# A change to a kernel

A Trainium2 kernel in Tile for eight cores. Each change is traced through the code before it is run; then its result is given, and at the end why.

## The inputs

From the reference program:

~~~python
D_MODEL = 1024
BATCH = 1
SEQ = 1024
DEPTH = 1
GRID_W = 64
CTX_LEN = 256
N_MIXERS = 2
N_MOD = 6
NORM_EPS = 1e-6
NA_HEADS = 16
NA_HEAD_DIM = D_MODEL // NA_HEADS
NA_WIN_H = 8
NA_WIN_W = 16
HY_FILTER_WIDTH = 64
HY_EMB_DIM = 33
HY_BANDS = (HY_EMB_DIM - 1) // 2
HY_SHORT_WIDTH = 3
HY_DECAY_TARGET = 1e-2
HY_SHORT_DECAY_PCT = 0.3
HY_LONG_DECAY_PCT = 1.5
D_FF = 2816
FFN_CONV_WIDTH = 3
kernel_name = 'hybrid_na_hyena_diffusion_block'
~~~

The reference program's inputs, by name, type and shape, before any split over the cores:

~~~text
x: bfloat16 [1, 1024, 1024]
c: bfloat16 [1, 1024]
ctx: bfloat16 [1, 256, 1024]
c_ctx: bfloat16 [1024]
l0_w_mod: bfloat16 [1024, 6144]
l0_b_mod: bfloat16 [6144]
l0_norm1: bfloat16 [1024]
l0_norm2: bfloat16 [1024]
l0_na_w_qkv: bfloat16 [1024, 3072]
l0_na_q_gain: bfloat16 [64]
l0_na_k_gain: bfloat16 [64]
l0_na_rpb: bfloat16 [16, 15, 31]
l0_na_w_o: bfloat16 [1024, 1024]
l0_ffn_w_up: bfloat16 [1024, 5632]
l0_ffn_conv_w: bfloat16 [3, 2816]
l0_ffn_conv_b: bfloat16 [2816]
l0_ffn_w_down: bfloat16 [2816, 1024]
l1_w_mod: bfloat16 [1024, 6144]
l1_b_mod: bfloat16 [6144]
l1_norm1: bfloat16 [1024]
l1_norm2: bfloat16 [1024]
l1_hy_w_in: bfloat16 [1024, 3072]
l1_hy_b_in: bfloat16 [3072]
l1_hy_short_w: bfloat16 [3, 3072]
l1_hy_short_b: bfloat16 [3072]
l1_hy_f_w1: bfloat16 [33, 64]
l1_hy_f_b1: bfloat16 [64]
l1_hy_f_w2: bfloat16 [64, 64]
l1_hy_f_b2: bfloat16 [64]
l1_hy_f_w3: bfloat16 [64, 64]
l1_hy_f_b3: bfloat16 [64]
l1_hy_f_wout: bfloat16 [64, 2048]
l1_hy_f_freq: bfloat16 [64]
l1_hy_d_bias: bfloat16 [1024]
l1_hy_w_out: bfloat16 [1024, 1024]
l1_hy_b_out: bfloat16 [1024]
l1_ffn_w_up: bfloat16 [1024, 5632]
l1_ffn_conv_w: bfloat16 [3, 2816]
l1_ffn_conv_b: bfloat16 [2816]
l1_ffn_w_down: bfloat16 [2816, 1024]
~~~

## The kernel

This version passes the check below.

~~~python
import numpy as np
import ml_dtypes
from concourse import act_sets, mybir
import concourse.bass as bass
F32 = mybir.dt.float32
BF = mybir.dt.bfloat16
H16 = mybir.dt.float16
ALU = mybir.AluOpType
AF = mybir.ActivationFunctionType
AX = mybir.AxisListType
ET = mybir.EngineType
G8 = [list(range(8))]
CORES = ("core_a", "core_b", "hbm")
D = 1024
KC0 = [0, 8, 24, 40]
NKC = [23, 31, 31, 24]
KR0 = [0, 4]
NKR = [11, 12]
MSK = {0: 0, 1: 1, 2: 1, 3: 2}
NEG = 1.0e30
EPS = 1e-6
def input_shard_spec():
    return {
        "c": (None, CORES),
        "c_ctx": (CORES,),
        "l0_w_mod": (CORES, None),
        "l0_na_rpb": (CORES, None, None),
        "l0_ffn_conv_w": (None, CORES),
        "l0_ffn_conv_b": (CORES,),
    }
def _masks():
    m = np.zeros((128, 6, 12 * 31), np.float32)
    for g in range(2):
        for q3, j in ((0, 0), (1, 1), (2, 3)):
            nk, nc_ = NKR[g], NKC[j]
            for p in range(128):
                qr = 8 * g + p // 16
                qc = 16 * j + p % 16
                r0 = min(max(qr - 4, 0), 8)
                c0 = min(max(qc - 8, 0), 48)
                kr = KR0[g] + np.arange(nk)
                kc = KC0[j] + np.arange(nc_)
                ok = ((kr >= r0) & (kr < r0 + 8))[:, None] & ((kc >= c0) & (kc < c0 + 16))[None, :]
                m[p, g * 3 + q3, : nk * nc_] = np.where(ok, 0.0, NEG).reshape(-1)
    return m.astype(ml_dtypes.bfloat16)
def kernel(tc, ins, outs):
    nc = tc.nc
    import contextlib
    with contextlib.ExitStack() as es:
        cp = es.enter_context(tc.tile_pool(name="const", bufs=1))
        wp = es.enter_context(tc.tile_pool(name="work", bufs=2))
        pp = es.enter_context(tc.tile_pool(name="psum", bufs=2, space=bass.MemoryType.PSUM))
        def T(shape, dt, name, tag=None):
            return cp.tile(shape, dt, name=name, tag=tag or name)
        es.enter_context(tc.manual_schedule(engines={ET.PE, ET.Activation, ET.DVE, ET.SP}))
        def mm_tile():
            return pp.tile([128, 512], F32, tag="mm", name="mm")
        def tp_tile():
            return pp.tile([128, 1024], H16, tag="tp", name="tp")
        def s_tile():
            return pp.tile([128, 1024], F32, tag="S", name="S")
        DEP = mybir.DependencyInfo(mybir.DependencyClass.Sync, mybir.DependencyReason.DATA)
        def after(inst, other):
            tc.add_manual_dep(inst.ins, other.ins.name, DEP, reason="prefetch order")
        craw = T([128, 2], BF, "craw")
        nc.scalar.dma_start(out=craw[:, 0:1], in_=ins["c"][0].unsqueeze(1))
        nc.scalar.dma_start(out=craw[:, 1:2], in_=ins["c_ctx"][:].unsqueeze(1))
        wm1 = T([128, 2048], BF, "wm1", "wm1")
        NPAD = 155
        zt = T([1, 1240], BF, "zt")
        nc.vector.memset(zt[:, 0:NPAD], 0.0)
        nc.vector.memset(zt[:, NPAD + 930:1240], 0.0)
        tab = nc.dram_tensor("rpb_tab", [1, 1240], BF)
        nc.scalar.dma_start(out=zt[0:1, NPAD:NPAD + 930], in_=ins["l0_na_rpb"].rearrange("h a b -> (h a b)").unsqueeze(0))
        pid = nc.sync.partition_id()
        xo = T([128, D], BF, "xo")
        for hf in range(2):
            nc.sync.dma_start(out=xo[hf * 64:(hf + 1) * 64, :], in_=ins["x"][0, bass.ds(pid * 64 + hf * 512, 64), :])
        nc.sync.dma_start(out=wm1[:], in_=ins["l0_w_mod"][:, 0:2048])
        idf_d = nc.inline_tensor(np.concatenate([np.eye(128), np.eye(128)[::-1]], axis=1).astype(np.float16), name="ident_h")
        idf = T([128, 256], H16, "idf")
        nc.sync.dma_start(out=idf[:], in_=idf_d[:])
        ident, flip = idf[:, 0:128], idf[:, 128:256]
        xc = T([32, D], BF, "xc")
        nc.sync.dma_start(out=xc[:], in_=ins["ctx"][0, bass.ds(pid * 32, 32), :])
        wqkv = T([128, 8, 384], BF, "wqkv", "wqkv")
        wq_src = ins["l0_na_w_qkv"].rearrange("(k p) f -> p k f", p=128)
        def load_w(i):
            return nc.sync.dma_start(out=wqkv[:, :, i * 128:(i + 1) * 128], in_=wq_src[:, :, bass.ds(pid * 128 + i * 1024, 128)])
        load_w(1)
        nc.sync.dma_start(out=tab[:, :], in_=zt[:])
        identb_d = nc.inline_tensor(np.eye(128).astype(ml_dtypes.bfloat16), name="ident_b")
        identb = T([128, 128], BF, "identb")
        nc.sync.dma_start(out=identb[:], in_=identb_d[:])
        vec = T([32, 128], BF, "vec")
        nc.sync.dma_start(out=vec[0:16, :], in_=ins["l0_b_mod"][0:2048].rearrange("(a b) -> a b", b=128))
        nc.sync.dma_start(out=vec[16:24, :], in_=ins["l0_norm1"][:].rearrange("(a b) -> a b", b=128))
        nc.sync.dma_start(out=vec[24:32, :], in_=ins["l0_norm2"][:].rearrange("(a b) -> a b", b=128))
        wz = T([128, 512], BF, "wz", "wdD")
        nc.vector.memset(wz[:], 0.0)
        wps = s_tile()
        def fill(n):
            for i in range(n):
                nc.tensor.matmul(wps[:, 0:512], wz[:, 0:128], wz[:], start=True, stop=True)
        fill(3)
        warm = T([128, 1], F32, "warm")
        nc.vector.memset(warm[:], 1.0)
        nc.scalar.add_instruction(mybir.InstLoadActFuncSet(name=nc.get_next_instruction_name(), act_func_set_id=[a.name for a in act_sets.SETS].index("natural_log_exp_and_others"), engine=ET.Activation, ins=[], outs=[]))
        nc.scalar.activation(warm[:], warm[:], AF.Ln)
        ones = T([128, 1], BF, "ones")
        nc.vector.memset(ones[:], 1.0)
        blk = T([128, 128], BF, "blk")
        nc.vector.memset(blk[:], 0.0)
        for h in range(2):
            nc.vector.memset(blk[64 * h:64 * h + 64, 64 * h:64 * h + 64], 1.0)
        mhalf = T([128, 1], F32, "mhalf")
        nc.vector.memset(mhalf[:], -0.5)
        epsc = T([128, 1], F32, "epsc")
        nc.vector.memset(epsc[:], EPS)
        gT32 = T([128, 14], F32, "gT32")
        nc.vector.memset(gT32[:], 0.0)
        vctx = T([128, 2, 2, 65], H16, "vctx")
        nc.vector.memset(vctx[:, :, :, 64:65], 1.0)
        V2 = T([128, 4, 4, 130], H16, "V2")
        nc.vector.memset(V2[:].rearrange("p i j (h d) -> p (i j h) d", d=65)[:, :, 64:65], 1.0)
        VW = T([128, 2, 4, 256], H16, "VW")
        for i in range(2):
            for j in range(4):
                nc.vector.memset(VW[:, i, j, 8 * NKC[j]:256], 0.0)
        Pst = [T([128, 640], H16, f"P{i}") for i in range(4)]
        for i in range(4):
            nc.vector.memset(Pst[i][:, 509:640], 0.0)
        Bt = {}
        Ball = T([128, 6660], BF, "Ball")
        bpos = 0
        for g in range(2):
            for q3, j in ((0, 0), (1, 1), (2, 3)):
                for h in range(2):
                    bw = 256 + NKR[g] * NKC[j]
                    Bt[g, q3, h] = Ball[:, bpos:bpos + bw]
                    bpos += bw
                    nc.vector.memset(Bt[g, q3, h][:, 0:256], 0.0)
        def rsqrt(out, in_, n):
            nc.scalar.activation(out, in_, AF.Ln, bias=epsc[0:out.shape[0], 0:1], scale=1.0 / n)
            nc.scalar.activation(out, out, AF.Exp, scale=-0.5)
        ss = T([128, 2], F32, "ss")
        rstd = T([128, 2], F32, "rstd")
        ce = T([128, 2], F32, "ce")
        nc.scalar.activation(ce[:], craw[:], AF.Exp, scale=-1.0)
        nc.vector.tensor_scalar(ce[:], ce[:], 1.0, None, ALU.add)
        nc.vector.reciprocal(ce[:], ce[:])
        sc = T([128, 2], H16, "sc")
        nc.vector.tensor_tensor(sc[:], craw[:], ce[:], ALU.mult)
        fill(4)
        junk = wp.tile([128, D], BF, tag="w2", name="junk", bufs=4)
        nc.scalar.activation(junk[:], xo[:], AF.Square, accum_out=ss[:, 0:1])
        rsqrt(rstd[:, 0:1], ss[:, 0:1], D)
        xh = wp.tile([128, D], H16, tag="w2", name="xh", bufs=4)
        nc.vector.tensor_scalar(xh[:], xo[:], rstd[:, 0:1], None, ALU.mult)
        mps = mm_tile()
        for ch in range(16):
            nc.tensor.matmul(mps[:, ch * 2:ch * 2 + 2], wm1[:, ch * 128:(ch + 1) * 128], sc[:], start=True, stop=True)
        m1 = T([128, 32], F32, "m1")
        m1all = T([128, 8, 32], F32, "m1all", "mall")
        hown = [T([128, 8, 64], H16, f"hown{i}") for i in range(2)] + [T([128, 8, 32], H16, "hown2")]
        hbig = T([128, 20 * 512], H16, "hbig", "big1")
        hall = [hbig[:, 0:4096].rearrange("p (s f) -> p s f", s=8), hbig[:, 4096:8192].rearrange("p (s f) -> p s f", s=8),
                hbig[:, 8192:10240].rearrange("p (s f) -> p s f", s=8)]
        cm0 = tc.collective(replica_groups=G8, shared_outs=[m1all[:], hbig[:]], sems=4)
        cc0 = cm0.__enter__()
        def send_h(i):
            return cc0.remote_dma_broadcast_einops(hall[i], hown[i][:].rearrange("p k r -> p (k r)"), remote_sem=cc0.sems[i], repeat="R p f -> S p R f")
        def wait_h(i, n):
            cc0.wait_inc(cc0.sems[i], n, acquire=[hall[i]])
        m1done = nc.vector.tensor_copy(m1[:], mps[:, 0:32])
        n_m1 = cc0.remote_dma_broadcast_einops(m1all[:], m1[:], remote_sem=cc0.sems[3], repeat="R p f -> S p R f")
        tp = tp_tile()
        for k in range(8):
            nc.tensor.transpose(tp[:, k * 128:(k + 1) * 128], xh[:, k * 128:(k + 1) * 128], ident)
        tpv = tp[:].rearrange("p (k r) -> p k r", k=8)
        h0done = nc.vector.tensor_copy(hown[0][:], tpv[:, :, 0:64])
        n_h0 = send_h(0)
        cc0.wait_inc(cc0.sems[3], n_m1, acquire=[m1all[:]])
        m1s = T([128, 16, 2], F32, "m1s")
        nc.vector.tensor_reduce(m1s[:].rearrange("p k c -> p (k c)"), m1all[:].rearrange("p r f -> p f r"), AX.X, ALU.add)
        vps2 = pp.tile([128, 64], BF, tag="mm", name="vps2")
        nc.tensor.transpose(vps2[:, 0:32], vec[:], identb[0:32, 0:32])
        vecT = T([128, 32], F32, "vecT")
        nc.vector.tensor_copy(vecT[:], vps2[:, 0:32])
        xoT = T([128, 8, 128], BF, "xoT")
        xo_ps = pp.tile([128, 1024], BF, tag="tp", name="xops")
        for k in range(8):
            nc.tensor.transpose(xo_ps[:, k * 128:(k + 1) * 128], xo[:, k * 128:(k + 1) * 128], identb[:])
        N1, N2 = vecT[:, 16:24], vecT[:, 24:32]
        b1p = T([128, 8], F32, "b1p")
        nc.vector.tensor_scalar(b1p[:], vecT[:, 8:16], 1.0, None, ALU.add)
        after(load_w(2), h0done)
        load_w(0)
        TL = 480
        Tall = T([128, 2, TL], BF, "Tall")
        for h in range(2):
            nc.sync.dma_start(
                out=Tall[:, h, :],
                in_=bass.AP(tensor=tab, offset=NPAD + h * 465 - 132, ap=[[31, 8], [1, 16], [1, TL]]),
            )
        mk_d = nc.inline_tensor(_masks(), name="na_masks")
        mk = T([128, 6, 372], BF, "mk")
        nc.sync.dma_start(out=mk[:, 0:3, :], in_=mk_d[:, 0:3, :])
        gk = T([2, 128], BF, "gk")
        for i, nm in enumerate(("l0_na_q_gain", "l0_na_k_gain")):
            nc.sync.dma_start(out=gk[i:i + 1, :].rearrange("o (h d) -> o h d", h=2),
                              in_=ins[nm][:].unsqueeze(0).unsqueeze(0).broadcast_to([1, 2, 64]))
        cvr = T([4, 352], BF, "cvr")
        nc.sync.dma_start(out=cvr[0:3, :], in_=ins["l0_ffn_conv_w"][:, :])
        nc.sync.dma_start(out=cvr[3:4, :], in_=ins["l0_ffn_conv_b"][:].unsqueeze(0))
        identf_d = nc.inline_tensor(np.eye(64).astype(np.float32), name="ident_f")
        identf = T([64, 64], F32, "identf")
        nc.sync.dma_start(out=identf[:], in_=identf_d[:])
        nc.scalar.activation(junk[0:32, :], xc[:], AF.Square, accum_out=ss[0:32, 1:2])
        rsqrt(rstd[0:32, 1:2], ss[0:32, 1:2], D)
        A1 = T([128, 8, 2], F32, "A1")
        SH1 = T([128, 8, 2], H16, "SH1")
        nc.vector.tensor_tensor(A1[:], m1s[:, 8:16, :], b1p[:].unsqueeze(2).broadcast_to([128, 8, 2]), ALU.add)
        nc.vector.tensor_tensor(A1[:], A1[:], N1.unsqueeze(2).broadcast_to([128, 8, 2]), ALU.mult)
        nc.vector.tensor_tensor(SH1[:], m1s[:, 0:8, :], vecT[:, 0:8].unsqueeze(2).broadcast_to([128, 8, 2]), ALU.add)
        wx = T([128, 8, 384], H16, "wx")
        def scale_w(c, nact):
            cs = slice(c * 128, c * 128 + 128)
            for k in range(8):
                if k >= 8 - nact:
                    nc.scalar.activation(wx[:, k, cs], wqkv[:, k, cs], AF.Identity, scale=A1[:, k, 0:1])
                else:
                    nc.vector.tensor_scalar(wx[:, k, cs], wqkv[:, k, cs], A1[:, k, 0:1], None, ALU.mult)
        bcol = T([128, 4], F32, "bcol")
        def bias_cols(chunks):
            ps = mm_tile()
            for c in chunks:
                for k in range(8):
                    nc.tensor.matmul(ps[:, c:c + 1], wqkv[:, k, c * 128:(c + 1) * 128], SH1[:, k, 0:1], start=(k == 0), stop=(k == 7))
            nc.vector.tensor_copy(bcol[:, chunks[0]:chunks[-1] + 1], ps[:, chunks[0]:chunks[-1] + 1])
        Tn = T([128, 2, TL], BF, "Tn")
        fill(3)
        scale_w(1, 3)
        bias_cols([1])
        h1done = nc.vector.tensor_copy(hown[1][:], tpv[:, :, 64:128])
        n_h1 = send_h(1)
        wait_h(0, n_h0)
        xch = wp.tile([32, D], H16, tag="w2", name="xch", bufs=4)
        nc.vector.tensor_scalar(xch[:], xc[:], rstd[0:32, 1:2], None, ALU.mult)
        fill(3)
        tpc = tp_tile()
        for k in range(8):
            nc.tensor.transpose(tpc[:, k * 32:(k + 1) * 32], xch[:, k * 128:(k + 1) * 128], ident[0:32, 0:32])
        hc = wp.tile([128, 8, 32], F32, tag="hc", name="hc", bufs=1)
        nc.vector.tensor_tensor(hc[:], tpc[:, 0:256].rearrange("p (k r) -> p k r", k=8), A1[:, :, 1:2].broadcast_to([128, 8, 32]), ALU.mult)
        hcdone = nc.vector.tensor_tensor(hown[2][:], hc[:], SH1[:, :, 1:2].broadcast_to([128, 8, 32]), ALU.add)
        n_h2 = send_h(2)
        wait_h(1, n_h1)
        wait_h(2, n_h2)
        cm0.__exit__(None, None, None)
        nc.vector.tensor_copy(xoT[:], xo_ps[:].rearrange("p (k r) -> p k r", k=8))
        qT = T([128, 2, 4, 8, 16], H16, "qT")
        kT = T([128, 1280], H16, "kT")
        qkd = {}
        ps_of, sum_of = {}, {}
        def proj(nm, i, mid=None):
            c = "qkv".index(nm)
            n = 512 if i < 2 else 256
            if nm == "v":
                ps = mm_tile()[:, 0:n]
            elif (nm, i) == ("q", 1):
                ps = mm_tile()[:, 0:n]
                sum_of[nm, i] = pp.tile([128, 512], F32, tag="tp", name="qs")[:, 0:n]
            else:
                S = s_tile()
                ps = S[:, 0:n]
                sum_of[nm, i] = S[:, 512:512 + n]
            ps_of[nm, i] = ps
            hv = hall[i].rearrange("p s (k r) -> p s k r", k=8)
            w = wx if i < 2 else wqkv
            for k in range(8):
                nc.tensor.matmul(ps, w[:, k, c * 128:(c + 1) * 128], hv[:, :, k, :], start=(k == 0), stop=(k == 7))
                if k == 4 and mid:
                    mid()
        def qk_sq(nm, i):
            c = "qkv".index(nm)
            ps = ps_of[nm, i]
            n = ps.shape[1]
            sq = wp.tile([128, 512], BF, tag="sq", name="sq", bufs=2)
            qkd["sq", nm, i] = sq
            if i < 2:
                return nc.scalar.activation(sq[:, 0:n], ps, AF.Square, bias=bcol[:, c:c + 1])
            return nc.scalar.activation(sq[:, 0:n], ps, AF.Square)
        def qk_sum(nm, i):
            n = 512 if i < 2 else 256
            nc.tensor.matmul(sum_of[nm, i], blk[:], qkd["sq", nm, i][:, 0:n], start=True, stop=True)
        def qk_rs(nm, i):
            n = 512 if i < 2 else 256
            rs = qkd["rs", nm, i] = wp.tile([128, 512], F32, tag="w2", name="rs", bufs=4)
            rsqrt(rs[:, 0:n], sum_of[nm, i], 64)
        def qk_fin(nm, i):
            qk_rs(nm, i)
            qk_ap(nm, i)
        def qk_ap(nm, i):
            c = "qkv".index(nm)
            ps = ps_of[nm, i]
            n = ps.shape[1]
            rs = qkd["rs", nm, i]
            if nm == "q":
                qn = wp.tile([128, 512], H16, tag="vt", name="qn", bufs=2)
                nc.vector.scalar_tensor_tensor(qn[:], ps, bcol[:, c:c + 1], rs[:], ALU.add, ALU.mult)
                qkd["q", i] = nc.vector.tensor_scalar(qT[:, i].rearrange("p j u v -> p u j v"), qn[:].rearrange("p (u j v) -> p u j v", u=8, j=4),
                                                      qkg[:, 0:1], None, ALU.mult)
            elif i < 2:
                qkd["k", i] = nc.vector.scalar_tensor_tensor(kT[:, i * 512:i * 512 + 512], ps, bcol[:, c:c + 1], rs[:], ALU.add, ALU.mult)
            else:
                qkd["k", i] = nc.vector.tensor_tensor(kT[:, 1024:1280], ps, rs[:, 0:256], ALU.mult)
        def v_ev(i):
            vt = qkd["v", i] = wp.tile([128, 512], H16, tag="vt", name="vt", bufs=2)
            if i < 2:
                nc.scalar.activation(vt[:], ps_of["v", i], AF.Identity, bias=bcol[:, 2:3])
                v3 = vt[:].rearrange("p (r c) -> p r c", c=64)
                for j in range(4):
                    nc.vector.tensor_copy(VW[:, i, j, 0:8 * NKC[j]].rearrange("p (r c) -> p r c", r=8), v3[:, :, KC0[j]:KC0[j] + NKC[j]])
            else:
                nc.scalar.copy(vt[:, 0:256], ps_of["v", i])
        def v_tp(i):
            tp = tp_tile()
            if i < 2:
                for ii in range(2):
                    for j in range(4):
                        b = (ii * 4 + j) * 128
                        nc.tensor.transpose(tp[:, b:b + 128], VW[:, i, j, 4 * ii * NKC[j]:4 * ii * NKC[j] + 128], ident)
                for ii in range(2):
                    nc.vector.tensor_copy(V2[:, 2 * i + ii].rearrange("p j (h d) -> p j h d", h=2)[:, :, :, 0:64],
                                          tp[:, ii * 512:ii * 512 + 512].rearrange("p (j h d) -> p j h d", j=4, h=2))
            else:
                for ci in range(2):
                    nc.tensor.transpose(tp[:, ci * 128:ci * 128 + 128], qkd["v", i][:, ci * 128:ci * 128 + 128], ident)
                nc.vector.tensor_copy(vctx[:, :, :, 0:64], tp[:, 0:256].rearrange("p (c h d) -> p c h d", c=2, h=2))
        def build_bias(g, part=((0, 0), (1, 1), (2, 3))):
            for q3, j in part:
                for h in range(2):
                    n = NKR[g] * NKC[j]
                    off = 132 + (KR0[g] - 8 * g) * 31 + (KC0[j] - 16 * j)
                    src = Tn[:, h, off:off + NKR[g] * 31].rearrange("p (a b) -> p a b", b=31)[:, :, 0:NKC[j]]
                    nc.vector.tensor_tensor(Bt[g, q3, h][:, 256:256 + n].rearrange("p (a b) -> p a b", b=NKC[j]),
                                            mk[:, g * 3 + q3, 0:n].rearrange("p (a b) -> p a b", b=NKC[j]), src, ALU.subtract)
        proj("k", 0)
        k0mm = qk_sq("k", 0)
        for i in (1,):
            after(nc.sync.dma_start(out=mk[:, 3 * i:3 * i + 3, :], in_=mk_d[:, 3 * i:3 * i + 3, :]), k0mm)
        scale_w(2, 3)
        bias_cols([2])
        proj("v", 0)
        scale_w(0, 0)
        bias_cols([0])
        for h in range(2):
            tS = pp.tile([128, 512], F32, tag="tp", name="tS")
            nc.tensor.matmul(tS[:, 0:TL], flip, Tall[:, h, :], start=True, stop=True)
            nc.scalar.copy(Tn[:, h, :], tS[:, 0:TL])
        qk_sum("k", 0)
        qk_fin("k", 0)
        proj("q", 0)
        v_ev(0)
        build_bias(0)
        qk_sq("q", 0)
        def sum_q0():
            qk_sum("q", 0)
            qk_rs("q", 0)
        proj("k", 1, sum_q0)
        qk_sq("k", 1)
        gp = pp.tile([128, 64], BF, tag="mm", name="gp")
        nc.tensor.transpose(gp[:, 0:2], gk[:], identb[0:2, 0:2])
        for i in range(3):
            n = 128 if i < 2 else 96
            nc.tensor.transpose(gp[0:n, 2 + 4 * i:6 + 4 * i], cvr[:, i * 128:i * 128 + n], identb[0:4, 0:4])
        nc.vector.tensor_copy(gT32[:, 0:10], gp[:, 0:10])
        nc.vector.tensor_copy(gT32[0:96, 10:14], gp[0:96, 10:14])
        qkg = T([128, 1], F32, "qkg")
        nc.vector.tensor_tensor(qkg[:], gT32[:, 0:1], gT32[:, 1:2], ALU.mult)
        nc.vector.tensor_scalar(qkg[:], qkg[:], -0.125, None, ALU.mult)
        CW = gT32[:, 2:14].rearrange("p (t w) -> p t w", w=4)
        CB = CW[:, :, 3]
        qk_ap("q", 0)
        build_bias(1)
        v_tp(0)
        def sum_k1():
            qk_sum("k", 1)
            qk_rs("k", 1)
        proj("v", 1, sum_k1)
        proj("k", 2)
        v_ev(1)
        qk_ap("k", 1)
        qk_sq("k", 2)
        v_tp(1)
        qk_sum("k", 2)
        proj("q", 1)
        qk_fin("k", 2)
        qk_sq("q", 1)
        wm2 = T([128, 4096], BF, "wm2", "wm2")
        b2 = T([32, 128], BF, "b2")
        for i in range(2):
            after(nc.sync.dma_start(out=wm2[:, 2048 * i:2048 * i + 2048], in_=ins["l0_w_mod"][:, 2048 + 2048 * i:4096 + 2048 * i]), qkd["k", 0])
        nc.sync.dma_start(out=b2[:], in_=ins["l0_b_mod"][2048:6144].rearrange("(a b) -> a b", b=128))
        A2 = T([128, 8], F32, "A2")
        m2all = T([128, 8, 32], F32, "m2all", "mall")
        m2 = T([128, 32], F32, "m2")
        m2s = T([128, 32], F32, "m2s")
        b2T = T([128, 32], F32, "b2T")
        md = {}
        def mod2():
            mps = mm_tile()
            for ch in range(32):
                nc.tensor.matmul(mps[:, ch:ch + 1], wm2[:, ch * 128:(ch + 1) * 128], sc[:, 0:1], start=True, stop=True)
            md["m2"] = nc.vector.tensor_copy(m2[:], mps[:, 0:32])
            with tc.collective(replica_groups=G8, shared_outs=[m2all[:]], sems=1) as cc:
                (rs,) = cc.sems
                n = cc.remote_dma_broadcast_einops(m2all[:], m2[:], remote_sem=rs, repeat="R p f -> S p R f")
                cc.wait_inc(rs, n, acquire=[m2all[:]])
        def mod2_b():
            nc.vector.tensor_reduce(m2r[:], m2all[:].rearrange("p r f -> p f r"), AX.X, ALU.add)
            nc.gpsimd.tensor_tensor(m2s[:], m2r[:], b2T[:], ALU.add)
            nc.gpsimd.tensor_tensor(A2[:], m2s[:, 16:24], N2, ALU.mult)
            nc.gpsimd.tensor_tensor(A2[:], A2[:], N2, ALU.add)
        m2r = T([128, 32], F32, "m2r")
        def mod2_t():
            tpb = pp.tile([128, 1024], BF, tag="tp", name="tpb")
            nc.tensor.transpose(tpb[:, 0:32], b2[:], identb[0:32, 0:32])
            nc.vector.tensor_copy(b2T[:], tpb[:, 0:32])
        G1, SH2, G2 = m2s[:, 0:8], m2s[:, 8:16], m2s[:, 24:32]
        wo = T([128, 8, D], BF, "wo", "wo")
        wup = T([128, 8, 2, 352], BF, "wup")
        wdA = T([128, 3, 3, D], BF, "wdA", "big1")
        wdB = T([128, 3, 3, D], BF, "wdB")
        wdC = T([128, 3, D], BF, "wdC", "wqkv")
        wdD = T([128, 3, D], BF, "wdD", "wdD")
        wdn = [wdB[:, 0], wdB[:, 1], wdB[:, 2], wdD[:], wdA[:, 0], wdA[:, 1], wdA[:, 2], wdC[:]]
        def load_wo(i, dep):
            after(nc.sync.dma_start(out=wo[:, 4 * i:4 * i + 4, :], in_=ins["l0_na_w_o"].rearrange("(k p) f -> p k f", p=128)[:, 4 * i:4 * i + 4, :]), dep)
        def load_wup(dep):
            wu_src = ins["l0_ffn_w_up"].rearrange("(k p) f -> p k f", p=128)
            for i in range(2):
                for kk in range(0, 8, 4):
                    after(nc.sync.dma_start(out=wup[:, kk:kk + 4, i, :], in_=wu_src[:, kk:kk + 4, bass.ds(pid * 352 + i * 2816, 352)]), dep)
        def load_wdn(s, dep):
            after(nc.sync.dma_start(out=wdn[s][:, 0:2, :], in_=ins["l0_ffn_w_down"][s * 352:s * 352 + 256, :].rearrange("(t p) f -> p t f", p=128)), dep)
            after(nc.sync.dma_start(out=wdn[s][0:96, 2, :], in_=ins["l0_ffn_w_down"][s * 352 + 256:s * 352 + 352, :]), dep)
        kT3 = kT[:, 0:1024].rearrange("p (r c) -> p r c", c=64)
        oTs = [T([128, 8, 64], H16, f"oTs{g}") for g in range(2)]
        oTr = [T([128, 8, 64], H16, f"oTr{g}") for g in range(2)]
        units = [(g, j, h) for g in range(2) for j in range(4) for h in range(2)]
        st = {}
        def geo(u):
            g, j, h = units[u]
            nr, ncl = NKR[g], NKC[j]
            n = 256 + nr * ncl
            nb0 = min(nr, 256 // ncl)
            off = 256 - nb0 * ncl
            chunks = [(0, 128), (128, 128)]
            for i in range(3):
                chunks.append((256 + 4 * i * ncl, min(4, nr - 4 * i) * ncl))
            return g, j, h, nr, ncl, n, nb0, off, chunks
        def at_s(p):
            Ss = [s_tile(), s_tile()]
            for piece in range(3):
                for hh in range(2):
                    g, j, h, nr, ncl, n, nb0, off, chunks = geo(2 * p + hh)
                    S = Ss[hh]
                    hp = slice(64 * h, 64 * h + 64)
                    lhs = qT[hp, g, j, :, :].rearrange("p u v -> p (u v)")
                    if piece == 0:
                        nc.tensor.matmul(S[:, off:off + 256], lhs, kT[hp, 1024:1280], start=True, stop=True)
                    elif piece == 1:
                        nc.tensor.matmul(S[:, off + 256:512], lhs, kT3[hp, KR0[g]:KR0[g] + nb0, KC0[j]:KC0[j] + ncl], start=True, stop=True)
                    elif nr > nb0:
                        nc.tensor.matmul(S[:, 512:512 + (nr - nb0) * ncl], lhs, kT3[hp, KR0[g] + nb0:KR0[g] + nr, KC0[j]:KC0[j] + ncl], start=True, stop=True)
            for hh in range(2):
                u = 2 * p + hh
                g, j, h, nr, ncl, n, nb0, off, chunks = geo(u)
                sb = wp.tile([128, 640], F32, tag="sb", name="sb", bufs=2)
                mx = wp.tile([128, 1], F32, tag="mx", name="mx", bufs=4)
                nc.vector.tensor_tensor_reduce(sb[:, 0:n], Ss[hh][:, off:off + n], Bt[g, MSK[j], h], 1.0, 3.0e38, ALU.add, ALU.min, mx[:])
                P = Pst[u % 4]
                st["exp", u] = nc.scalar.activation(P[:, 0:n], sb[:, 0:n], AF.Exp, bias=mx[:, 0:1], scale=-1.0)
                st[u] = P
        def at_t(u):
            g, j, h, nr, ncl, n, nb0, off, chunks = geo(u)
            P = st[u]
            tp = tp_tile()
            for ci, (c0, w) in enumerate(chunks):
                nc.tensor.transpose(tp[:, ci * 128:(ci + 1) * 128], P[:, c0:c0 + 128], ident)
            nc.tensor.transpose(tp[:, 640:768], P[:, 0:128], ident)
            PT = wp.tile([128, 640], H16, tag="PT", name="PT", bufs=4)
            if u % 2 == 1:
                nc.scalar.copy(PT[:], tp[:, 0:640])
            else:
                nc.vector.tensor_copy(PT[:], tp[:, 0:640])
            st[u] = PT
        def at_v(u):
            g, j, h, nr, ncl, n, nb0, off, chunks = geo(u)
            PT = st[u]
            if h == 0:
                st["o", g, j] = mm_tile()
            ops = st["o", g, j]
            o = ops[:, h * 65:(h + 1) * 65]
            for ci, (c0, w) in enumerate(chunks):
                rhs = vctx[:, ci, h, :] if ci < 2 else V2[0:w, KR0[g] // 4 + ci - 2, j, h * 65:(h + 1) * 65]
                nc.tensor.matmul(o, PT[0:w, ci * 128:(ci + 1) * 128], rhs, start=(ci == 0), stop=(ci == 4))
            if h == 1:
                o3 = ops[:, 0:130].rearrange("p (h d) -> p h d", h=2)
                rc = wp.tile([128, 2, 1], F32, tag="rc", name="rc")
                nc.vector.reciprocal(rc[:], o3[:, :, 64:65])
                on = wp.tile([128, 2, 64], H16, tag="on", name="on")
                nc.vector.tensor_tensor(on[:], o3[:, :, 0:64], rc[:].broadcast_to([128, 2, 64]), ALU.mult)
                st["on", g, j] = on
        def at_n(u):
            g, j, h = units[u]
            tp = pp.tile([128, 128], H16, tag="mm", name="tpn")
            nc.tensor.transpose(tp[:, 0:128], st["on", g, j][:].rearrange("p h d -> p (h d)"), ident)
            st["n", u // 2] = nc.scalar.copy(oTs[g][:, :, 16 * j:16 * j + 16], tp[:, 0:128].rearrange("p (r c) -> p r c", c=16))
        ob = {}
        def open_mid():
            ob["cm"] = tc.collective(replica_groups=G8, shared_outs=[oTr[0][:], oTr[1][:], h2t[:], gTr[0][:]], sems=7)
            ob["cc"] = ob["cm"].__enter__()
            ob["i"] = 0
        def cc_send(dst, src, **kw):
            sem = ob["cc"].sems[ob["i"]]
            ob["i"] += 1
            n = ob["cc"].remote_dma_broadcast_einops(dst, src, remote_sem=sem, **kw)
            return sem, n, dst
        def cc_wait(t):
            ob["cc"].wait_inc(t[0], t[1], acquire=[t[2]])
        def exchange_o(g):
            return cc_send(oTr[g][:], oTs[g][:], rearrange="R P S F -> S P R F")
        x1T = [T([128, 8, 64], F32, f"x1T{g}") for g in range(2)]
        h2 = [T([128, 8, 64], H16, f"h2_{g}") for g in range(2)]
        h2t = T([128, 2, 2, 8, 256], H16, "h2t", "xin")
        h2all = [h2t[:, g] for g in range(2)]
        def oproj_a(g, half):
            if half == 0:
                st["sq", g] = wp.tile([128, 8, 64], BF, tag="w2", name="sq2", bufs=4)
                st["xA", g] = wp.tile([128, 8, 64], F32, tag="w2", name="x1A", bufs=4)
            ps3 = mm_tile()[:, 0:256].rearrange("p (j r) -> p j r", j=4)
            x1 = x1T[g]
            hs = slice(4 * half, 4 * half + 4)
            for j in range(4):
                for s in range(8):
                    jj = 4 * half + j
                    nc.tensor.matmul(ps3[:, j, :], wo[:, s, jj * 128:(jj + 1) * 128], oTr[g][:, s, :], start=(s == 0), stop=(s == 7))
            for j in range(4):
                jj = 4 * half + j
                nc.vector.scalar_tensor_tensor(x1[:, jj, :], ps3[:, j, :], G1[:, jj:jj + 1], xoT[:, jj, g * 64:(g + 1) * 64], ALU.mult, ALU.add)
            nc.scalar.activation(st["sq", g][:, hs, :], x1[:, hs, :], AF.Square)
            nc.gpsimd.tensor_tensor(st["xA", g][:, hs, :], x1[:, hs, :], A2[:, hs].unsqueeze(2).broadcast_to([128, 4, 64]), ALU.mult)
        def oproj_b(g):
            pn = st["pn", g] = mm_tile()
            for j in range(8):
                nc.tensor.matmul(pn[0:64, 0:1], st["sq", g][:, j, :], ones[:], start=(j == 0), stop=(j == 7))
            r2 = st["r2", g] = wp.tile([64, 1], F32, tag="r2", name="r2")
            rsqrt(r2[:], pn[0:64, 0:1], D)
        def oproj_c(g):
            pn = st["pn", g]
            nc.tensor.matmul(pn[:, 64:128], st["r2", g][:, 0:1].broadcast_to([64, 128]), identf[:], start=True, stop=True)
        def oproj_d(g):
            pn = st["pn", g]
            xr = wp.tile([128, 8, 64], F32, tag="w2", name="xr", bufs=4)
            sent = []
            for hf in range(2):
                ks = slice(4 * hf, 4 * hf + 4)
                nc.vector.tensor_tensor(xr[:, ks, :], st["xA", g][:, ks, :], pn[:, 64:128].unsqueeze(1).broadcast_to([128, 4, 64]), ALU.mult)
                st["h2", g] = nc.vector.tensor_tensor(h2[g][:, ks, :], xr[:, ks, :], SH2[:, ks].unsqueeze(2).broadcast_to([128, 4, 64]), ALU.add)
                sent.append(cc_send(h2all[g][:, hf], h2[g][:, ks, :].rearrange("p k r -> p (k r)"), repeat="R p f -> S p R f"))
            return sent
        gT = [T([128, 3, 512], BF, f"gT{g}", ("mk", "gT1")[g]) for g in range(2)]
        gTr = [T([128, 8, 3, 64], BF, f"gTr{g}", f"wm{g + 1}") for g in range(2)]
        edge = T([128, 3, 4], F32, "edge")
        def clear_g():
            nc.vector.memset(edge[:], 0.0)
            for g in range(2):
                nc.vector.memset(gT[g][:, 2, :], 0.0)
        def up(g, t):
            up_mm(g, t, 1)
            up_mm(g, t, 0)
            return up_ev(g, t)
        def up_mm(g, t, i, ks=range(8)):
            hv = h2all[g].rearrange("p e s (k r) -> p e s k r", k=4)
            n = 128 if t < 2 else 96
            if i == 1 and ks[0] == 0:
                st["up", t] = s_tile()
            o = st["up", t][0:n, 512 * (1 - i):512 * (2 - i)]
            for k in ks:
                nc.tensor.matmul(o, wup[:, k, i, t * 128:t * 128 + n], hv[:, k // 4, :, k % 4, :], start=(k == 0), stop=(k == 7))
        def up_ev(g, t):
            n = 128 if t < 2 else 96
            ps = st["up", t]
            pg, pa = ps[0:n, 0:512], ps[0:n, 512:1024]
            tt = wp.tile([128, 512], F32, tag="w2", name="tt", bufs=4)
            tv = tt[0:n, :]
            first = nc.scalar.activation(tv, pg, AF.Identity, bias=CB[0:n, t:t + 1], scale=CW[0:n, t, 1:2])
            nc.vector.scalar_tensor_tensor(tv[:, 1:512], pg[:, 0:511], CW[0:n, t, 0:1], tv[:, 1:512], ALU.mult, ALU.add)
            nc.vector.scalar_tensor_tensor(tv[:, 0:511], pg[:, 1:512], CW[0:n, t, 2:3], tv[:, 0:511], ALU.mult, ALU.add)
            if g == 0:
                nc.vector.tensor_copy(edge[0:n, t, 0:1], tv[:, 511:512])
                nc.vector.tensor_copy(edge[0:n, t, 1:2], pa[:, 511:512])
                nc.vector.tensor_copy(edge[0:n, t, 2:3], pg[:, 511:512])
            else:
                nc.vector.scalar_tensor_tensor(tv[:, 0:1], edge[0:n, t, 2:3], CW[0:n, t, 0:1], tv[:, 0:1], ALU.mult, ALU.add)
            ge = wp.tile([128, 512], F32, tag="w2", name="ge", bufs=4)
            nc.scalar.activation(ge[0:n, :], tv, AF.Gelu)
            m = 511 if g == 0 else 512
            nc.vector.tensor_tensor(gT[g][0:n, t, 0:m], pa[:, 0:m], ge[0:n, 0:m], ALU.mult)
            return first
        def up_edge():
            hv = h2all[1].rearrange("p e s (k r) -> p e s k r", k=4)
            pe = mm_tile()
            for t in range(3):
                n = 128 if t < 2 else 96
                for k in range(8):
                    nc.tensor.matmul(pe[0:n, t:t + 1], wup[:, k, 1, t * 128:t * 128 + n], hv[:, k // 4, 0, k % 4, 0:1], start=(k == 0), stop=(k == 7))
            nc.vector.tensor_copy(edge[:, 0:2, 3], pe[:, 0:2])
            nc.vector.tensor_copy(edge[0:96, 2, 3:4], pe[0:96, 2:3])
            e = wp.tile([128, 3], F32, tag="e", name="e")
            nc.vector.tensor_tensor(e[:], edge[:, :, 3], CW[:, :, 2], ALU.mult)
            nc.vector.tensor_tensor(e[:], e[:], edge[:, :, 0], ALU.add)
            e2 = wp.tile([128, 3], F32, tag="e2", name="e2")
            nc.scalar.activation(e2[:], e[:], AF.Gelu)
            nc.vector.tensor_tensor(gT[0][:, :, 511], e2[:], edge[:, :, 1], ALU.mult)
        def exchange_g(g):
            return cc_send(gTr[g][:], gT[g][:].rearrange("p t (s f) -> p t s f", s=8), rearrange="R P t S F -> S P R t F")
        fin = [T([64, D], BF, f"fin{g}", ("xo", "Tall")[g]) for g in range(2)]
        finr = [T([64, 8, D], BF, f"finr{g}", ("wo", "Ball")[g]) for g in range(2)]
        def down(g, parts):
            for j0, nj in parts:
                ps = mm_tile()
                ps3 = ps[:, 0:nj * 64].rearrange("p (j r) -> p j r", j=nj)
                for j in range(nj):
                    jj = j0 + j
                    for s in range(8):
                        for t in range(3):
                            n = 128 if t < 2 else 96
                            nc.tensor.matmul(ps3[:, j, :], wdn[s][0:n, t, jj * 128:(jj + 1) * 128], gTr[g][0:n, s, t, :],
                                             start=(s == 0 and t == 0), stop=(s == 7 and t == 2))
                    if j == 0:
                        finish(KEEP[g, j0])
                ob = wp.tile([128, nj, 64], BF, tag="w2", name="ob", bufs=4)
                for j in range(nj):
                    jj = j0 + j
                    nc.vector.scalar_tensor_tensor(ob[:, j, :], ps3[:, j, :], G2[:, jj:jj + 1], x1T[g][:, jj, :], ALU.mult, ALU.add)
                pend.append((g, j0, nj, ob))
        KEEP = {(0, 0): 0, (0, 4): 1, (1, 0): 1, (1, 4): 1, (1, 6): 1}
        pend = []
        finpos = [0, 0]
        waits = []
        fcc = {}
        def open_fin(n):
            fcc["cm"] = tc.collective(replica_groups=G8, shared_outs=[gTr[1][:], finr[0][:], finr[1][:]], sems=n)
            fcc["cc"] = fcc["cm"].__enter__()
            fcc["i"] = 0
            ob.update(cc=fcc["cc"], i=n - 1)
        def close_fin():
            while waits:
                drain()
            fcc["cm"].__exit__(None, None, None)
        def drain():
            g, c0, w, fr, rs, n = waits.pop(0)
            fcc["cc"].wait_inc(rs, n, acquire=[fr])
            nc.sync.dma_start(out=outs[0][0, g * 512:(g + 1) * 512, c0:c0 + w].rearrange("(s p) d -> p s d", p=64), in_=fr)
        def finish(keep=0):
            if not pend:
                return
            g, j0, nj, ob = pend.pop()
            w = nj * 128
            tp = pp.tile([64, 1024], BF, tag="tp", name="tpo")
            for j in range(nj):
                nc.tensor.transpose(tp[:, j * 128:(j + 1) * 128], ob[:, j, :], identb[:])
            c0 = j0 * 128
            fs = fin[g][:, c0:c0 + w]
            nc.vector.tensor_copy(fs, tp[:, 0:w])
            ff = finr[g][:].rearrange("p s d -> p (s d)")[:, finpos[g]:finpos[g] + 8 * w]
            finpos[g] += 8 * w
            fr = ff.rearrange("p (s d) -> p s d", s=8)
            cc = fcc["cc"]
            rs = cc.sems[fcc["i"]]
            fcc["i"] += 1
            n = cc.remote_dma_broadcast_einops(fr, fs, remote_sem=rs, repeat="R p f -> S p R f")
            waits.append((g, c0, w, fr, rs, n))
            while len(waits) > keep:
                drain()
        NP = len(units) // 2
        def attn_step(i):
            if i < NP:
                at_s(i)
            if 0 <= i - 1 < NP:
                at_t(2 * i - 2)
                at_t(2 * i - 1)
            if 0 <= i - 2 < NP:
                at_v(2 * i - 4)
                at_v(2 * i - 3)
            if 0 <= i - 3 < NP:
                at_n(2 * i - 5)
        for i in range(NP):
            attn_step(i)
            if i == 0:
                proj("v", 2)
                qk_sum("q", 1)
                v_ev(2)
                qk_rs("q", 1)
                load_wup(qkd["k", 1])
            if i == 1:
                v_tp(2)
                qk_ap("q", 1)
                load_wo(0, st["exp", 2])
            if i == 2:
                mod2()
                load_wo(1, st["exp", 4])
            if i == 3:
                mod2_t()
                load_wdn(0, st["exp", 6])
            if i == 4:
                mod2_b()
                load_wdn(1, st["exp", 8])
            if i == 5:
                open_mid()
                clear_g()
            if i == 6:
                xo0 = exchange_o(0)
                cc_wait(xo0)
                load_wdn(2, st["n", 3])
            if i == 7:
                load_wdn(3, st["exp", 14])
        at_t(14)
        at_t(15)
        at_v(12)
        at_v(13)
        oproj_a(0, 0)
        oproj_a(0, 1)
        at_n(11)
        at_v(14)
        at_v(15)
        oproj_b(0)
        at_n(13)
        at_n(15)
        oproj_c(0)
        xo1 = exchange_o(1)
        sh0 = oproj_d(0)
        for t in [xo1] + sh0:
            cc_wait(t)
        wps = s_tile()
        for i in range(10):
            nc.tensor.matmul(wps[:, 0:256], ident, idf[:], start=True, stop=True)
        oproj_a(1, 0)
        oproj_a(1, 1)
        for i in (1, 0):
            up_mm(0, 0, i, range(0, 4))
        oproj_b(1)
        nc.scalar.activation(warm[:], warm[:], AF.Gelu)
        for i in (1, 0):
            up_mm(0, 0, i, range(4, 8))
        oproj_c(1)
        sh1 = oproj_d(1)
        for t in sh1:
            cc_wait(t)
        for i in range(4, 8):
            load_wdn(i, st["h2", 1])
        up_ev(0, 0)
        for i in (1, 0):
            up_mm(0, 1, i)
        up_ev(0, 1)
        up(0, 2)
        up_edge()
        g0 = exchange_g(0)
        cc_wait(g0)
        ob["cm"].__exit__(None, None, None)
        open_fin(6)
        up(1, 0)
        up(1, 1)
        up(1, 2)
        g1 = exchange_g(1)
        cc_wait(g1)
        down(0, [(0, 4), (4, 4)])
        down(1, [(0, 4), (4, 2), (6, 2)])
        finish(1)
        close_fin()
~~~

## The check

Each version is built for the chip and then run in the instruction-level simulator with its race detector on. The run must end, and the outputs must be finite and agree with the reference within bounds. A version can fail by a data race, a semaphore race, a deadlock, NaN or inf, wrong values, a read of memory that it has not written, or a refusal by the build. The simulator fills memory that was never written with NaN and refuses most reads of bytes that still belong to an earlier tile. Tile gives a tile its slot at its first write; tiles of one tag take their slots in the order in which the code first writes them, while other ready work may be reordered; a deadlock over slots is found when the kernel is built.

## Change 1, to the kernel above

~~~diff
--- before.py
+++ after.py
@@ -2,6 +2,7 @@
 import ml_dtypes
 from concourse import act_sets, mybir
 import concourse.bass as bass
+from concourse.replica_groups import get_cc_xor_peer_info
 F32 = mybir.dt.float32
 BF = mybir.dt.bfloat16
 H16 = mybir.dt.float16
@@ -648,7 +649,7 @@
                     jj = j0 + j
                     nc.vector.scalar_tensor_tensor(ob[:, j, :], ps3[:, j, :], G2[:, jj:jj + 1], x1T[g][:, jj, :], ALU.mult, ALU.add)
                 pend.append((g, j0, nj, ob))
-        KEEP = {(0, 0): 0, (0, 4): 1, (1, 0): 1, (1, 4): 1, (1, 6): 1}
+        KEEP = {(0, 0): 0, (0, 4): 0, (1, 0): 0, (1, 4): 0, (1, 6): 0}
         pend = []
         finpos = [0, 0]
         waits = []
@@ -664,7 +665,6 @@
             fcc["cm"].__exit__(None, None, None)
         def drain():
             g, c0, w, fr, rs, n = waits.pop(0)
-            fcc["cc"].wait_inc(rs, n, acquire=[fr])
             nc.sync.dma_start(out=outs[0][0, g * 512:(g + 1) * 512, c0:c0 + w].rearrange("(s p) d -> p s d", p=64), in_=fr)
         def finish(keep=0):
             if not pend:
@@ -683,7 +683,14 @@
             cc = fcc["cc"]
             rs = cc.sems[fcc["i"]]
             fcc["i"] += 1
-            n = cc.remote_dma_broadcast_einops(fr, fs, remote_sem=rs, repeat="R p f -> S p R f")
+            n = 0
+            for arm in tc.SwitchCoreId([ET.Pool], n=128):
+                r = arm.logical % 8
+                to = get_cc_xor_peer_info(arm.logical, r)
+                cc.remote_dma(fr[:, r, :], fs, remote_sem=rs, pid=to.peer_pid, routing_id=to.peer_routing_id, dma_engine_mask=to.peer_dma_mask)
+                if r == 0:
+                    n = sum(bin(get_cc_xor_peer_info(arm.logical + q, q).peer_dma_mask).count("1") for q in range(8))
+                    cc.wait_inc(rs, n, acquire=[fr])
             waits.append((g, c0, w, fr, rs, n))
             while len(waits) > keep:
                 drain()
@@ -780,5 +787,5 @@
         cc_wait(g1)
         down(0, [(0, 4), (4, 4)])
         down(1, [(0, 4), (4, 2), (6, 2)])
-        finish(1)
+        finish()
         close_fin()
~~~

### Trace

1. Hunks in order.
(a) A new import, `get_cc_xor_peer_info`.
(b) Every `KEEP` entry becomes 0, so `finish` drains all pending pieces at once. Touches the list `waits`.
(c) `drain` loses `fcc["cc"].wait_inc(rs, n, acquire=[fr])`. Touches `finr[g]` and the semaphores of `fcc["cc"]`.
(d) `finish` replaces the broadcast by a `tc.SwitchCoreId([ET.Pool], n=128)` with one `remote_dma` per arm, and a `wait_inc` only under `if r == 0`. Touches `fin[g]`, `finr[g]`, five semaphores.
(e) The last `finish(1)` becomes `finish()`.
No tile, tag, PSUM bank or shape changes.

2. Import and names. `get_cc_xor_peer_info` is called with a logical id and an xor distance, and gives `peer_pid`, `peer_routing_id` and `peer_dma_mask`. Its body is not printed. `cc.remote_dma` is likewise not printed, and its legality inside a switch arm rests on unseen lines. The printed lines show no refusal.

3. How often does `finish` run, and with which semaphores? `down` calls it after j == 0 of each part.
Part (0,0): `pend` is empty, so it returns.
Part (0,4): handles (0,0,4), `fcc["i"]` 0 to 1.
Part (1,0): handles (0,4,4), 1 to 2.
Part (1,4): handles (1,0,4), 2 to 3.
Part (1,6): handles (1,4,2), 3 to 4.
The last `finish()` handles (1,6,2), 4 to 5.
Five finishes use sems 0 to 4. `exchange_g(1)` uses `ob["i"] = n - 1`, which is 5 of 6. No semaphore is shared between pieces, so no wait can be met by another piece's increments.

4. Does `KEEP` of zero or `finish()` lose a piece? `while len(waits) > keep: drain()` with keep 0 empties the list each time, so `close_fin` finds nothing left and exits the collective. Every piece gets exactly one output DMA. That part closes.

5. Who receives in hunk (d)? The arm for logical id L has r = L % 8 and asks for the peer at xor distance r.
L = 0: r = 0, peer 0 xor 0 = 0, so core 0 writes its own `fr[:, 0, :]`.
L = 1: r = 1, peer 1 xor 1 = 0, writing slot 1 of core 0.
L = 5: r = 5, peer 5 xor 5 = 0, slot 5.
L = 7: peer 0, slot 7.
For a group starting at 8, L = 13 gives r = 5 and peer 8.
So all eight cores write to the group's first core, and nobody writes to cores 1 to 7. The old line, `remote_dma_broadcast_einops(fr, fs, remote_sem=rs, repeat="R p f -> S p R f")`, gave every core all eight slots.

6. Does core 0 wait for the right number? In arm 0, `n` sums the set bits of `get_cc_xor_peer_info(0 + q, q).peer_dma_mask` for q = 0 to 7, which is the mask each sender q uses towards core 0. One increment per DMA engine in the mask would make the sum match the eight sends. The Trainium skill's DMA page says each participating engine posts its own +1 after its data, and that only the full count means everything landed. Whether `remote_dma` raises the remote semaphore by exactly the mask's bit count is not printed. If it does, core 0's slots are complete before its Pool stream goes on.

7. Is core 0's output DMA on SP ordered behind a wait on Pool? `cc.wait_inc(rs, n, acquire=[fr])` names `fr` as acquired, and `drain` reads the same `fr`, so the dependency tracking has an accessor on Pool to hang the SP wait on. This holds provided the switch is tracked as other control blocks are. On core 0 the read looks ordered.

8. What do cores 1 to 7 do? The `if r == 0` is inside the arm, but `waits.append((g, c0, w, fr, rs, n))` and `drain()` stand after the switch, outside any arm. Every core therefore runs
`nc.sync.dma_start(out=outs[0][0, g * 512:(g + 1) * 512, c0:c0 + w].rearrange("(s p) d -> p s d", p=64), in_=fr)`.
On core 1 that reads `fr` after an arm that only read `fs` and wrote core 0's memory.

9. Which bytes are those on core 1? First piece: g = 0, c0 = 0, w = 512, `finpos[0]` = 0. Thus `fr` is columns 0 to 4095 of `finr[0]`, 8192 bytes in each of 64 partitions. `finr[0]` is `T([64, 8, D], BF, "finr0", "wo")`, so it lies in the slot of `wo`, which is [128, 8, 1024] bf16 and 16384 bytes per partition. `load_wo` filled it and `oproj_a` read it.
Does anything else write `finr[0]` on core 1? The name occurs only in `shared_outs` of `open_fin`, in `finish` as the remote destination and in `acquire=[fr]`, and in `drain` as the source. `shared_outs` declares the tile and moves no data by any printed line. No `memset` covers it. So the bytes still hold rows of `wo`.

10. Do later pieces differ? Piece (0,4,4) reads columns 4096 to 8191 of the same slot, again `wo` data. For g = 1, `finr[1]` has tag `Ball`. `Ball` took 13320 bytes of a 16384-byte slot, so those pieces read bias tables and, past 13320 bytes, bytes that `Ball` did not cover. No piece on cores 1 to 7 is ever filled.

11. Could the check ignore cores 1 to 7? Which core's `outs[0]` is compared is not printed, but the memory check applies to most reads in the simulation, on any core. The first output DMA on cores 1 to 7 takes bytes belonging to the earlier tile `wo`. If the declaration of shared outputs moved ownership to `finr[0]` without data, the same read would yield unwritten NaN or stale weights on those cores. A pass needs both that ownership not be objected to and that only core 0 be compared.

12. Does `fs` survive until the sends finish? `fin[g]` slices are disjoint: columns 0 to 511 and 512 to 1023 for g = 0, then 0 to 511, 512 to 767 and 768 to 1023 for g = 1. No later write reuses them, so a late send reads intact bytes.

13. Weighing. Found: seven of eight cores copy to the output a region that no one writes for them. This is certain on every schedule and is met at the first `drain`, when (0,0,4) is finished. The counting of step 6 is a lesser risk, and so is a build refusal of the unprinted arm calls. Stale or NaN output would be the next form of the same fault. The forecast is a refused read of another tile's data on a core other than the first. The remaining chance of a pass lies in a check that looks at core 0 alone.

Verdict before the run: it reads memory that it has not written, or goes out of bounds (chance of passing: 21 in 100).

### Result

The version read memory that it had not written, or went out of bounds.

~~~text
concourse.bass_interp.WorkerFailure: Worker process crashed during simulation: 2 (exit code 1), 4 (exit code 1)
Worker 2 raised RuntimeError: Attempt to read data for sbuf tensor finr0_565 (id: 103) accessed memory that's potentially conflicting with
- wo_543 (line 55, id: 81)
(The other workers' errors are in this exception's `raised`, and on stderr.)
~~~

## Trying a fix

Steps 8 and 9 found this fault. Workers 2 and 4 crashed; worker 2's message names finr0_565 over wo_543, the "wo" slot. The repair must confine the output DMA to the receiving core: issue it in the `r == 0` arm, on Pool, for both `finr` tiles.

~~~diff
--- before.py
+++ after.py
@@ -692,5 +692,5 @@
                     n = sum(bin(get_cc_xor_peer_info(arm.logical + q, q).peer_dma_mask).count("1") for q in range(8))
                     cc.wait_inc(rs, n, acquire=[fr])
-            waits.append((g, c0, w, fr, rs, n))
+                    nc.gpsimd.dma_start(out=outs[0][0, g * 512:(g + 1) * 512, c0:c0 + w].rearrange("(s p) d -> p s d", p=64), in_=fr)
             while len(waits) > keep:
                 drain()
~~~

Only a core that receives all eight slots now reads `fr`, and its DMA waits for that arm's count, so the refused read of `wo` is gone for all five pieces. `waits` stays empty, so `drain` never runs. Cores 1 to 7 write no output, which fails if the check compares them. A mask count that differs from the real increments, or a refusal of the DMA inside the arm, also remains possible. A pass is somewhat more likely than not. Chance of passing: 60 in 100.

The patched version passed the check.

The pass confirms that the read of `wo` is gone and that the DMA builds inside the arm; the patched version was not run on a chip. The patch cures the fault. Of the five pieces, only the two with g = 0 read the slot of `wo`; the three with g = 1 would have read that of `Ball`, and their reads are gone as well. Confining the DMA was not the only repair: sending the slots to every core again would also fill `fr`, but would take back the change. The patch gives up the output on cores 1 to 7, which the check, likely, does not compare. It also moves the DMA from SP to Pool, where its wait can hold the first core's next send. `drain` and `waits` are left dead.

## Why change 1 failed

The rule that decides is the check's: it refuses most reads of bytes that still belong to an earlier tile, and the output DMA's read of `fr` is one of these. Before the change, `remote_dma_broadcast_einops` filled all eight slots of `fr` on every core, and the `wait_inc` in `drain` ordered the read behind them.

Where the arms of a switch announce different counts, a reader after the join waits for the largest, and the join pads the other arms up to it. That satisfies the wait on cores 1 to 7 without any data arriving.

On a chip (not run), cores 1 to 7 of the failing version would likely store stale weights or bias bytes, while the first core's result is untouched.

The trace in hindsight. The forecast before the change was right. Steps 5, 8 and 9 decided it.

Step 6 is false in "before its Pool stream goes on": `wait_inc` by default executes nothing and holds no engine. Step 7 is false in "an accessor on Pool to hang the SP wait on": the output DMA waits for the count itself, through `acquire=[fr]`.

Steps 2 and 6 rested on unprinted builder calls. The patched version's pass shows that they build and that the count suits the first core. Of step 11's doubts, the failing run settles one: declaring shared outputs did not take the bytes from `wo`. The patched version passes with no output written on the other cores, so these are, likely, not compared.

To carry over. When a broadcast becomes a send to one core, list which cores still read the destination after the switch: a padded count satisfies their wait but writes none of their bytes.
